# A change to a kernel

A Trainium2 kernel in raw Bass. Each change is traced through the code before it is run; then its result is given, and at the end why.

## The inputs

From the reference program:

~~~python
D_MODEL = 2048
BATCH = 1
SEQ = 256
DEPTH = 2
CHUNK = 64
Q_BLOCK = 128
N_A = DEPTH // 2
N_B = DEPTH - N_A
CONV_E = D_MODEL
CONV_WIDTH = 31
DIFF_HEADS = 8
DIFF_HEAD_DIM = 128
DIFF_QK = DIFF_HEADS * 2 * DIFF_HEAD_DIM
DIFF_V = DIFF_HEADS * 2 * DIFF_HEAD_DIM
EPS = 1e-6
DEPTH_2 = 1
SB_HEADS = 8
SB_HEAD_DIM = 128
SB_WIDTH = SB_HEADS * SB_HEAD_DIM
MLA_HEADS = 8
MLA_NOPE_DIM = 128
MLA_ROPE_DIM = 64
MLA_QK_DIM = MLA_NOPE_DIM + MLA_ROPE_DIM
MLA_V_DIM = 128
MLA_WIDTH = MLA_HEADS * MLA_V_DIM
Q_LORA_RANK = 512
KV_LORA_RANK = 256
ROPE_THETA = 10000.0
D_MIX = SB_WIDTH + MLA_WIDTH
IN_SPLITS = (SB_WIDTH, SB_WIDTH, SB_WIDTH, SB_WIDTH,
             Q_LORA_RANK, KV_LORA_RANK, MLA_ROPE_DIM, MLA_WIDTH)
D_IN = sum(IN_SPLITS)
_drawn_inputs = setup_inputs
def setup_inputs(seed=0):
    out = dict(first_inputs(seed))
    for name, value in second_inputs(seed + 1).items():
        if name != "x":
            out[name + "_2"] = value
    return out
def setup_inputs(seed=0):
    import zlib
    import numpy as np
    out = dict(_drawn_inputs(seed))
    spreads = {}
    factors = {'a_norm_g': 3.519,
     'a_ln_g': 4.238,
     'a_ln_b': 4.827,
     'kv_norm_g': 4.303,
     'k_norm_g': 5.376,
     'b_norm_g': 4.44,
     'b_q_norm_g': 5.962,
     'b_lambda': 4.225,
     'b_subln_g': 21.717,
     'q_norm_w_2': 30.462,
     'kv_norm_w_2': 19.667,
     'pre_norm_w_2': 2.962,
     'post_norm_w_2': 49.4}
    for name, (base, spread) in spreads.items():
        noise = np.random.default_rng([zlib.crc32(name.encode()), seed]).standard_normal(out[name].shape)
        drawn = base * np.exp(spread * noise) if base else spread * noise
        out[name] = __import__('jax').numpy.asarray(drawn.astype(out[name].dtype))
    for name, factor in factors.items():
        out[name] = (out[name] * factor).astype(out[name].dtype)
    return out
~~~

## The kernel

This version passes the check below. Parts that the changes do not touch are left out, as marked.

~~~python
import math
import numpy as np
import concourse.bass as bass
from concourse import mybir
from contextlib import ExitStack
F32 = mybir.dt.float32
F32R = mybir.dt.float32r
ACT = mybir.ActivationFunctionType
ALU = mybir.AluOpType
AX = mybir.AxisListType
P = 128
SEQ = 256
TT = SEQ // P
D = 2048
KT = D // P
NC = 512
# ... lines 17 to 19 left out
DH = 128
ROT = 64
HEADS = 8
# ... lines 23 to 26 left out
CHUNKS = []
# ... lines 28 to 40 left out
for part in ("sb_q", "sb_k", "sb_v", "mla_gate", "sb_gate"):
    CHUNKS += [("w_in_2", IN2[part] + j * NC, NC, UP, "B", 0) for j in range(2)]
CHUNKS += [("w_out_2", j * NC, NC, UP[8:] + UP[:8], "A", 0) for j in range(4)]
C_Z, C_OUT, C_K, C_V, C_Q, C_ZB, C_OUTB = 8, 12, 16, 20, 24, 28, 32
C_CQ, C_CKV, C_QR, C_QN, C_KN, C_VN, C_SBQ, C_SBK, C_SBV, C_MG, C_SG, C_OUT2 = 36, 37, 38, 39, 41, 43, 45, 47, 49, 51, 53, 55
TURNED = set(range(C_QN, C_VN))
BY_HEADS = {C_QR: (DH + ROT, ROT)}
BY_HEADS.update({c: (DH + ROT, DH) for c in range(C_QN, C_KN)})
# ... lines 49 to 55 stand in the diff
        order[2 * i:2 * i + 2] = [2 * n, 2 * n + 1]
# ... lines 57 to 67 stand in the diff
                       + [(g["c"] + c, i) for i in range(at, to) for c in range(2)]
# ... lines 69 to 71 left out
DONE = [max(u for u, (c, _) in enumerate(UNITS) if c == n) + 1 for n in range(NCH)]
# ... lines 73 to 84 stand in the diff
RAW_SLOT = [u % (RAW_WIDE if WIDE_FROM <= u < WIDE_TO else RAW) for u in range(NU)]
LOADS = [2 if c in BY_HEADS else 1 for c, _ in UNITS]
# ... lines 87 to 161 left out
MLA_FROM, MLA_STEP = FIRST[C_SBQ] + 3, 5
# ... lines 163 to 169 left out
EVENTS = [(f"x{j}", "direct") for j in range(8)] + [(f"y{j}", "copy") for j in range(4)]
# ... lines 171 to 187 left out
LO_NO = {n: i for i, n in enumerate([n for n, k in EVENTS if k != "copy"])}
MUL_NO = {n: i for i, n in enumerate([n for n, k in EVENTS if k == "mul"])}
COPY_NO = {n: i for i, n in enumerate([n for n, k in EVENTS if k == "copy"])}
RS = [("x", 2), ("ln", 2), ("x1", 2)] + [(f"k{j}", 8) for j in range(4)] + [(f"q{j}", 8) for j in range(3)]
# ... lines 192 to 198 stand in the diff
                ("b_subln_g", 2), ("q_norm_w_2", 4), ("kv_norm_w_2", 2)):
    ROWS[name] = (sum(k for _, k in ROWS.values()), n)
# ... lines 201 to 212 left out
moments_full moments_ready normed silu_ready x1_ready x1_kept x1_scale_ready x2_ready x2_scale_ready
# ... lines 214 to 219 stand in the diff
s_scores s_soft s_keep s_log s_keep_hi s_keep_lo s_later s_logit s_weight s_masked s_out s_out_copied
d_v_hi d_v_lo d_pt_lo
y_scaled y_squared final_ready tok0_done post_partial post_guess last_scaled last_diag last_full last_ready last_stored""".split()
def hybrid_program(nc, t, out):
    with ExitStack() as ctx:
        def sb(name, shape, dt=F32):
            return ctx.enter_context(nc.sbuf_tensor(name, shape, dt))
        S = {n: ctx.enter_context(nc.semaphore(n)) for n in SEMS}
        with nc.sbuf_tensor("x_res_r", [P, TT, D], F32R) as x_res_r:
            pass
        x_res = sb("x_res", [P, TT, D])
        with nc.sbuf_tensor("tap_products", [P, SUMS + ADDENDS, 4, SEQ], F32) as tap_products:
            pass
        hi = {"B": sb("actB_hi", [P, KT, SEQ], F32R)}
        lo = {"B": sb("actB_lo", [P, KT, SEQ], F32R)}
        with nc.sbuf_tensor("room_a", [P, KT * SEQ], F32) as room_a:
            pass
        hi["A"] = sb("actA_hi", [P, KT, SEQ], F32R)
        lo["A"] = sb("actA_lo", [P, KT, SEQ], F32R)
        with nc.sbuf_tensor("w_raw", [P, RAW_WIDE, 2 * NC], F32) as w_raw:
            pass
        sb("w_raw_room", [P, RAW, 2 * NC])
        with nc.sbuf_tensor("heads_out_r", [P, 4, TT, 2 * DH], F32R) as heads_out_r:
# ... lines 243 to 246 left out
        with nc.sbuf_tensor("stage_r", [P, 2, TT, NC], F32R) as stage_r:
            pass
        stage = sb("stage", [P, 2, TT, NC])
        with nc.sbuf_tensor("work_r", [P, 2, 384], F32R) as work_r:
            pass
        work = sb("work", [P, 2, 384])
        with nc.sbuf_tensor("probs_r", [P, 384], F32R) as probs_r:
            pass
        probs_t = sb("probs_t", [P, 384])
# ... lines 256 to 258 left out
        after = sb("after", [P, P], F32R)
# ... lines 260 to 269 left out
        with nc.sbuf_tensor("aux_r", [P, 14592], F32R) as aux_r:
            pass
        aux = sb("aux", [P, 14592])
        PS = ctx.enter_context(nc.psum_tensor("PS", [P, 8, NC], F32))
# ... lines 274 to 292 left out
        H8 = HEADS * SEQ
        qn_t, kn_t, qr_t = view(0, HEADS, SEQ), view(H8, HEADS, SEQ), view(2 * H8, HEADS, SEQ)
        v_mla, sq_t, sk_t = view(3 * H8, TT, HEADS * DH), view(4 * H8, HEADS, SEQ), view(5 * H8, HEADS, SEQ)
        v_sb, kr_t = view(6 * H8, TT, HEADS * DH), view(7 * H8, SEQ)
# ... lines 297 to 301 left out
        junk = heads_out[:, :, :, :].rearrange("p a b c -> p (a b c)")
# ... lines 303 to 317 left out
        neg_max, sums, recips, neg_r = small(4), small(4), small(4), small(2)
# ... lines 319 to 334 left out
        def gain(name, i):
            r, _ = ROWS[name]
            return gains[:, r + i:r + i + 1]
# ... lines 338 to 344 stand in the diff
            w = CHUNKS[UNITS[u][0]][2]
            if u in KEPT:
                m = KEPT.index(u)
                return (hi["B"].rearrange("p k s -> p (k s)")[:, 2 * w * m:2 * w * (m + 1)],
                        lo["B"].rearrange("p k s -> p (k s)")[:, 2 * w * m:2 * w * (m + 1)])
            n = PART_SLOT[u]
            if n < PARTS:
                return w_hi[:, n, 0:2 * w], w_lo[:, n, 0:2 * w]
            return tuple(w_more[:, 2 * (n - PARTS) + i, :] for i in range(2))
        def bank_pair(i):
            return PS[:, 4 + i, :].rearrange("p (c s) -> p c s", c=2)
        def seven_acts(n):
            return aux[:, KT * SEQ:KT * SEQ + 512 * n].rearrange("p (k t n) -> p k t n", k=2 * n, t=TT)
        def seven_acts_hi(n):
# ... lines 359 to 365 stand in the diff
                room = hi["A"].rearrange("p k s -> p (k s)") if all_r else room_a
# ... lines 367 to 369 left out
        def sum_pair(n, half):
            return sum_room(n, half, False)
# ... lines 372 to 377 stand in the diff
        def joined(c, tok):
# ... lines 379 to 396 left out
        def chunk_done(eng, c):
            eng.wait_ge(S["units_done"], DONE[c])
        def transposed(eng, name):
            eng.wait_ge(S["t_full"], T_NO[name] + 1)
# ... lines 401 to 496 left out
        def _(act):
            n_chain = [0]
            def link(ins):
                n_chain[0] += 1
                ins.then_inc(S["act_chain"], 1)
                act.wait_ge(S["act_chain"], n_chain[0])
# ... lines 503 to 566 left out
            def squares_of_output(c, j):
                for tok in range(TT):
# ... lines 569 to 574 left out
                    if c == NCH - 1:
# ... lines 576 to 580 left out
                        nc.scalar.activation(r["y"], r["ln"], ACT.Exp, scale=-0.5).then_inc(S["post_guess"], 1)
            def evacuate(c, dst, func, scale, w=None, last=True):
                if func in (ACT.Silu, ACT.Sigmoid):
                    want(SILU if func == ACT.Silu else SIGMOID)
                chunk_done(act, c)
                for tok in range(TT):
                    ins = nc.scalar.activation(dst(tok), chunk_bank(c, tok, w), func,
                                               scale=1.0 if scale is None else scale[:, tok:tok + 1])
# ... lines 589 to 598 stand in the diff
            def z_stage(j):
                return stage_at(j) if j < 2 else lambda tok: z_late[:, 2 * (j - 2) + tok, :]
            r_x, r_x1, r_x2 = root["x"]["r"], root["x1"]["r"], root["x2"]["r"]
            want(EXP_LN)
            def x_parts(j):
                hi_parts(f"x{j}", "A", 2 * j, "a_norm_g", tiles=range(2), src=lambda i: x_t[:, 2 * j + i, :])
            split(0)
            split(1)
            x_parts(1)
# ... lines 608 to 623 stand in the diff
                        nc.scalar.activation(qn_t[:, h, :], PS[:, 6, 0:SEQ], ACT.Copy)\
# ... lines 625 to 633 left out
                for g in SEVEN:
# ... lines 635 to 640 stand in the diff
                    n = SEVEN_AT[u + 2]
                    for half in range(2):
# ... lines 643 to 648 stand in the diff
                        nc.scalar.activation(seven_acts_hi(m), seven_sums(aux, m), ACT.Copy)\
                            .then_inc(S["sevens_acts_hi"], 1)
                for n, g in enumerate(SEVEN):
                    if u == DONE[g["c"] + 1] + 1 and g["c"] < C_Q:
                        act.wait_ge(S["sevens_joined"], joins(g["c"] + 1))
                        for tok in range(TT):
                            at = (g["c"] - C_V) * NC
# ... lines 656 to 877 left out
                if s == 0 and c - 1 in TURNED:
# ... lines 879 to 881 left out
                    for i in range(2):
                        at = 4 * (j % 2) + 2 * i
                        ins = nc.scalar.activation(dst[:, at:at + 2, :],
                                                   chunk_bank(c - 1, i).rearrange("p (h n) -> p h n", h=2), ACT.Copy,
                                                   scale=scale)
                    ins.then_inc(S["chunk_read_act"], 1)
# ... lines 888 to 904 stand in the diff
                        act.wait_ge(S["s_scores"], h + 1)
# ... lines 906 to 965 left out
        def _(dve):
# ... lines 967 to 969 left out
            def note(ins):
                n_chain[0] += 1
                ins.then_inc(S["dve_chain"], 1)
                return n_chain[0]
            def link(ins):
                dve.wait_ge(S["dve_chain"], note(ins))
            def split(u):
# ... lines 977 to 979 left out
                if u < HALVED:
# ... lines 981 to 984 left out
                        lo_parts("A", 0, gain_of("a_norm_g", 0), tiles=(1,), src=lambda i: x_t[:, i, :])
                    dve.wait_ge(S["w_hi_ready"], u + 1)
                    V.tensor_tensor(w_lo[:, u, w:2 * w], w_raw[:, u, w:2 * w], w_hi[:, u, w:2 * w].bitcast(F32),
                                    ALU.subtract).then_inc(S["w_lo_ready"], 1)
# ... lines 989 to 992 left out
                V.tensor_tensor(wl, w_raw[:, RAW_SLOT[u], f:2 * w], wh.bitcast(F32), ALU.subtract)\
# ... lines 994 to 999 stand in the diff
                if n >= 2:
                    dve.wait_ge(S["units_done"], [v for v in SEVEN_AT][n - 2] + 2)
# ... lines 1002 to 1004 left out
                V.tensor_tensor(t1_t3, w_raw[:, at + 1, :].rearrange("p (m n) -> p m n", m=2),
                                w_raw[:, at:at + 2, 0:NC], ALU.subtract).then_inc(S["sums_made"], 1)
# ... lines 1007 to 1043 left out
            def finish_sevens(c):
                chunk_done(dve, c)
                dve.wait_ge(S["dve_chain"], n_chain[0])
                first = c == SEVEN[IN_SEVEN[c]]["c"]
                for tok in range(TT):
# ... lines 1049 to 1054 stand in the diff
                dve.wait_ge(S["t_hi_ready"], n_hi[0])
            def lo_parts(which, k0, g, tiles=range(4), done="lo_ready", src=None):
                src = src or (lambda i: bank_pair(i // 2)[:, i % 2, :])
# ... lines 1058 to 1129 left out
                lo_parts("A", 2 * j, gain_of("a_norm_g", 2 * j), tiles=range(2), src=lambda i: x_t[:, 2 * j + i, :])
            dve.wait_ge(S["columns_loaded"], 16)
            dve.wait_ge(S["x0_loaded"], 16)
            V.tensor_scalar(hi["A"][:, 0, :], x_t[:, 0, :], gain("a_norm_g", 0), None, ALU.mult)\
                .then_inc(S["x_first_hi"], 1)
            dve.wait_ge(S["x_first_hi"], 1)
            V.scalar_tensor_tensor(lo["A"][:, 0, :], x_t[:, 0, :], gain("a_norm_g", 0),
                                   hi["A"][:, 0, :].bitcast(F32), ALU.mult, ALU.subtract).then_inc(S["x_first_lo"], 1)
# ... lines 1138 to 1219 left out
            for u, (c, s) in enumerate(UNITS):
                h, b = divmod(u - DIFF_FROM, DIFF_STEP)
                if 0 <= h < HEADS:
# ... lines 1223 to 1242 left out
                    if b == 4:
                        dve.wait_ge(S["d_out"], h + 1)
                        V.tensor_copy(heads_out[:, h % 4, :, :],
                                      PS[:, 7, :].rearrange("p (t n) -> p t n", t=TT))\
                            .then_inc(S["on_ready"], 1)
                    if b == 3:
                        dve.wait_ge(S["d_pt_copied"], h + 1)
                        V.tensor_tensor(d_probs_lo, PS[:, 6, 0:384], probs_r[:, :].bitcast(F32), ALU.subtract)\
# ... lines 1251 to 1261 stand in the diff
                        link(V.reciprocal(recips[:, 0:2], sums[:, 0:2]))
# ... lines 1263 to 1280 left out
                for n, g in enumerate(SEVEN):
                    if u == g["units"][-1] + 2:
# ... lines 1283 to 1290 stand in the diff
                    if u == DONE[g["c"]]:
# ... lines 1292 to 1355 left out
                        ins = V.tensor_tensor(lo["B"][:, at, :], conv[:, at, :], hi["B"][:, at, :].bitcast(F32),
                                              ALU.subtract)
# ... lines 1358 to 1421 left out
                    link(V.tensor_tensor(ckv_scale, root["ckv"]["r"], r_x2, ALU.mult))
# ... lines 1423 to 1428 left out
                    lo_parts("A", 4, gain_of("kv_norm_w_2", 0), tiles=range(2))
# ... lines 1430 to 1481 left out
        def _(pe):
            T = nc.tensor
            def t_free(name):
# ... lines 1485 to 1488 left out
                if kind == "copy":
                    pe.wait_ge(S["t_copied"], COPY_NO[prev] + 1)
                elif kind == "mul":
                    pe.wait_ge(S["t_multiplied"], 2 * MUL_NO[prev] + 2)
                else:
# ... lines 1494 to 1505 stand in the diff
                for f, e, q0 in pieces:
# ... lines 1507 to 1511 left out
            def staged(buf):
                return lambda tok, i: stage_r[:, buf, tok, i * P:(i + 1) * P]
# ... lines 1514 to 1537 left out
            def products(u, toks=range(TT)):
# ... lines 1539 to 1545 stand in the diff
                        pe.wait_ge(S[name], n)
                    else:
                        pe.wait_ge(S["chunk_read_act" if c - 2 not in B_CHUNKS else "y_ready"],
                                   acts_up_to(c - 2) if c - 2 not in B_CHUNKS else (c - 1) // 2)
                pe.wait_ge(S["lo_ready"], LO_NO[source[c, kts[2 * i + 1]]] + 1)
                first, last = i == 0, i == len(kts) // 2 - 1
                opens_last = False
                if c in IN_SEVEN:
                    g = SEVEN[IN_SEVEN[c]]
                    opens_last = c == g["c"] + 1 and i == min(n for n in range(8) if n not in g["quads"])
# ... lines 1556 to 1566 stand in the diff
                        ins = T.matmul(bank, al, wh[:, kk, :], start=False, stop=last and kk == 1)
                if TT - 1 in toks:
                    ins.then_inc(S["units_done"], 1)
                elif u == NU - 1:
# ... lines 1571 to 1577 stand in the diff
                opens, closes = q == 0, q == len(g["quads"]) - 1
                def act_parts(kk, tok):
# ... lines 1580 to 1585 stand in the diff
                    return [part[:, kk * NC:(kk + 1) * NC] for part in split_slot(u)]
                def weight_sums(half, m):
                    return [part[:, m * NC:(m + 1) * NC] for part in (sum_pair_hi(n, half), sum_pair_lo(n, half))]
                def one(bank, a, b, start, stop=False):
                    T.matmul(PS[:, bank, :], a[0], b[0], start=start, stop=False)
                    T.matmul(PS[:, bank, :], a[0], b[1], start=False, stop=False)
                    return T.matmul(PS[:, bank, :], a[1], b[0], start=False, stop=stop)
                def third():
# ... lines 1594 to 1621 stand in the diff
                    ins.then_inc(S["units_done"], 1)
            def turned_products(u):
                c, i = UNITS[u]
                _, _, w, kts, which, k_first = CHUNKS[c]
                pe.wait_ge(S["chunk_read_act"], acts_up_to(c - 2))
                pe.wait_ge(S["lo_ready"], LO_NO[source[c, kts[2 * i + 1]]] + 1)
# ... lines 1628 to 1674 left out
            for u, (c, s) in enumerate(UNITS):
# ... lines 1676 to 1760 left out
                for j in range(2):
                    if u == QU_AT[j]:
                        pe.wait_ge(S["qu_roped"], 1)
                        t_free(f"qu{j}")
                        for pair in range(2):
                            for tok in range(TT):
# ... lines 1767 to 1781 stand in the diff
                    if b == 0:
                        if h:
                            pe.wait_ge(S["m_out_copied"], h)
                        else:
                            pe.wait_ge(S["t_copied"], COPY_NO["qu1"] + 1)
                            pe.wait_ge(S["chunk_read_act"], acts_up_to(C_VN + 1))
                        scores(6, [(qn_t[:, h, :], kn_t[:, h, :]), (qr_t[:, h, :], kr_t[:, :])])\
                            .then_inc(S["m_scores"], 1)
# ... lines 1790 to 1796 stand in the diff
                        T.matmul(PS[:, 6, 0:SEQ], v_mla[:, 0, h * DH:(h + 1) * DH], probs_t[:, 0:SEQ],
# ... lines 1798 to 1801 left out
                if 0 <= h < HEADS:
                    if b == 0:
                        if h:
                            pe.wait_ge(S["s_log"], h)
                        else:
                            pe.wait_ge(S["m_out_copied"], HEADS)
# ... lines 1808 to 1810 left out
                    if b == 2:
# ... lines 1812 to 1817 stand in the diff
                        T.matmul(PS[:, 7, 0:384], after[:, :], keep_lo, start=False, stop=False)
                        T.matmul(PS[:, 7, P:SEQ], neg_ones[:, :], keep_lo[:, SEQ:384], start=False, stop=True)\
                            .then_inc(S["s_later"], 1)
# ... lines 1821 to 1827 stand in the diff
                    T.matmul(PS[:, 7, P:SEQ], v_sb[:, 1, h * DH:(h + 1) * DH], w[:, SEQ:384],
# ... lines 1829 to 1849 left out
def acts_up_to(c):
    return sum(1 for n in range(c + 1) if n not in BY_DVE and n not in B_CHUNKS)
# ... lines 1852 to 1862 left out
    for tok in range(TT):
        dve.wait_ge(S["y_squared"], 2 * j + tok + 1)
        ins = nc.vector.tensor_tensor(yw[:, tok, j * NC:(j + 1) * NC], chunk_bank(c, tok),
                                      post_gain[:, j * NC:(j + 1) * NC], ALU.mult)
# ... lines 1867 to 1898 left out
~~~

## The check

Each version is built for the chip and then run in the instruction-level simulator with its race detector on. The run must end, and the outputs must be finite and agree with the reference within bounds. A version can fail by a data race, a semaphore race, a deadlock, NaN or inf, wrong values, a read of memory that it has not written, or a refusal by the build. The simulator fills memory that was never written with NaN and refuses most reads of bytes that still belong to an earlier tile.

## Change 1, to the kernel above

~~~diff
--- before.py
+++ after.py
@@ -49,7 +49,15 @@
 BY_HEADS.update({c: (2 * DH, DH) for c in range(C_KN, C_SBQ)})
 NCH = len(CHUNKS)
 SEVEN = [dict(c=C_V + 2, which="A", quads=(0, 2, 4, 6), kept=0), dict(c=C_Q, which="B", quads=(3, 5), kept=1)]
-for g in SEVEN:
+LATE = [dict(c=C_SBQ, which="B", quads=(2, 4, 6), col1=(2, 3), col2=(0, 1), more=(4, 5, 7), turned="qu1"),
+        dict(c=C_SBK, which="B", quads=(3, 5), col1=(4, 5), col2=(2, 3), more=(7, 0, 1), turned="sq1"),
+        dict(c=C_SBV, which="B", quads=(3, 5), col1=(0, 1), col2=(4, 5), more=(7, 2, 3), turned="sk1")]
+LATE_BANKS = {}
+for g in LATE:
+    LATE_BANKS[g["c"]], LATE_BANKS[g["c"] + 1] = g["col1"], g["col2"]
+LATE_SUMS = max(len(g["quads"]) for g in LATE)
+LATE_PLAIN = 2 * min(len(g["quads"]) for g in LATE)
+for g in SEVEN + LATE:
     plain = [i for i in range(KT // 2) if i not in g["quads"]]
     order = [0] * KT
     for n, i in enumerate([*g["quads"], *plain]):
@@ -57,11 +65,12 @@
     for c in (g["c"], g["c"] + 1):
         CHUNKS[c] = CHUNKS[c][:3] + (order,) + CHUNKS[c][4:]
 IN_SEVEN = {c: n for n, g in enumerate(SEVEN) for c in (g["c"], g["c"] + 1)}
+IN_LATE = {c: n for n, g in enumerate(LATE) for c in (g["c"], g["c"] + 1)}
 UNITS = [(c, i) for c in range(NCH) for i in range(len(CHUNKS[c][3]) // 2)]
 for first in (C_OUT, C_OUTB):
     n = UNITS.index((first, 0))
     UNITS[n:n + 16] = [(first + c, 2 * g + i) for g in range(4) for c in range(2) for i in range(2)]
-for g in SEVEN:
+for g in SEVEN + LATE:
     n = UNITS.index((g["c"], 0))
     at, to = g["quads"][0], g["quads"][-1] + 1
     UNITS[n:n + 16] = ([(g["c"] + c, i) for c in range(2) for i in range(at)]
@@ -73,12 +82,14 @@
 JUST_DONE = {u: c for c, u in enumerate(DONE)}
 FIRST = [next(u for u, (c, _) in enumerate(UNITS) if c == n) for n in range(NCH)] + [len(UNITS)]
 NU = len(UNITS)
-for g in SEVEN:
+for g in SEVEN + LATE:
     g["units"] = [UNITS.index((g["c"], i)) for i in g["quads"]]
-SEVEN_AT = {u: n for n, u in enumerate(u for g in SEVEN for u in g["units"])}
-BY_PARTS = [n for n, g in enumerate(SEVEN) for _ in g["quads"]]
+SEVEN_AT = {u: n for n, u in enumerate(u for g in SEVEN + LATE for u in g["units"])}
+BY_PARTS = [n for n, g in enumerate(SEVEN + LATE) for _ in g["quads"]]
+LATE_FROM = sum(len(g["quads"]) for g in SEVEN)
 KEEP_PAIRS = [max(len(g["quads"]) for g in SEVEN if g["kept"] == n) for n in range(2)]
 KEEP_AT = [FIRST[C_V + 2] - 8, FIRST[C_Q] - 1]
+LATE_ACTS_AT, LATE_DIFF_AT = DONE[C_CQ - 1] + 3, DONE[C_CQ - 1] + 9
 HALF_SPLIT = {u + 1 for u in SEVEN_AT}
 RAW, RAW_WIDE, PARTS = 4, 6, 3
 WIDE_FROM, WIDE_TO = 0, 100
@@ -192,7 +203,7 @@
 RS += [("o0", 2), ("q3", 8)] + [(f"o{h}", 2) for h in range(1, HEADS)] + [("x2", 2), ("cq", 2), ("ckv", 2)]
 RS_NO = {n: i for i, (n, _) in enumerate(RS)}
 SS_NO = {n: i for i, n in enumerate([n for n, _ in RS if n not in ("x", "ln")])}
-BY_DVE = set(range(C_OUT, C_V)) | set(range(C_Q, C_ZB)) | set(range(C_OUTB, C_CQ)) | set(range(C_OUT2, NCH))
+BY_DVE = set(range(C_SBQ, C_MG)) | set(range(C_OUT, C_V)) | set(range(C_Q, C_ZB)) | set(range(C_OUTB, C_CQ)) | set(range(C_OUT2, NCH))
 ROWS = {}
 for name, n in (("a_norm_g", 16), ("a_ln_g", 16), ("a_ln_b", 16), ("a_dw_b", 16), ("kv_norm_g", 16),
                 ("b_norm_g", 16), ("pre_norm_w_2", 16), ("k_norm_g", 1), ("b_q_norm_g", 1),
@@ -214,6 +225,7 @@
 lam_in lam_exp angle_ready sines_ready
 on_ready
 sevens_whole sevens_acts sevens_acts_hi sevens_acts_lo sums_made sums_hi sums_lo sevens_first sevens_joined sevens_scaled
+late_acts late_acts_hi late_acts_lo late_diff late_diff_hi late_diff_lo late_first late_joined late_done
 d_scores d_negmax d_exp d_probs d_pt d_pt_copied d_out d_gated
 cq_scaled ckv_scaled kr_staged kr_roped qu_roped
 m_scores m_negmax m_exp m_probs m_pt m_pt_copied m_out m_out_copied
@@ -338,7 +350,8 @@
         def act_hi(which, k):
             return hi[which][:, k, :]
         def chunk_bank(c, tok, w=None):
-            return PS[:, 2 * (c % 2) + tok, 0:(w or CHUNKS[c][2])]
+            bank = LATE_BANKS[c][tok] if c in LATE_BANKS else 2 * (c % 2) + tok
+            return PS[:, bank, 0:(w or CHUNKS[c][2])]
         def w_view(ring, slot, w):
             return ring[:, slot, 0:2 * w].rearrange("p (k n) -> p k n", k=2)
         def split_slot(u):
@@ -359,7 +372,34 @@
             return aux_r[:, KT * SEQ:KT * SEQ + 512 * n].rearrange("p (m q n) -> p m q n", m=4, q=n)
         def seven_sums(room, n):
             return room[:, KT * SEQ + 2048:KT * SEQ + 2048 + 512 * n].rearrange("p (m q n) -> p m q n", m=4, q=n)
+        def flat_a(part):
+            return part["A"].rearrange("p k s -> p (k s)")
+        def late_sums(part):
+            return flat_a(part)[:, 2 * NC * 2:2 * NC * 2 + 512 * LATE_SUMS]\
+                .rearrange("p (m q n) -> p m q n", m=4, q=LATE_SUMS)
+        def late_diffs(lo_part):
+            more = (lo if lo_part else hi)
+            at, n = 4 * NC + 512 * LATE_SUMS, KT - LATE_PLAIN - 8
+            return [aux_r[:, 6 * H8 + lo_part * 8 * P:6 * H8 + (lo_part + 1) * 8 * P],
+                    flat_a(more)[:, at:at + n * P]]
+        def late_diff(lo_part, k):
+            d = k - LATE_PLAIN
+            return late_diffs(lo_part)[d // 8][:, d % 8 * P:(d % 8 + 1) * P]
+        def late_join(g, half, tok):
+            if g["c"] == C_SBV:
+                return junk[:, (2 * half + tok) * NC:(2 * half + tok + 1) * NC]
+            return stage[:, half, tok, :]
+        def late_out(g, half, tok):
+            if g["c"] == C_SBV:
+                return v_sb[:, tok, half * NC:(half + 1) * NC]
+            return stage[:, half, tok, :]
         def sum_room(n, half, all_r):
+            if n >= LATE_FROM:
+                if n % 2 == 0:
+                    return (flat_a(hi) if all_r else room_a)[:, half * 2 * NC:(half + 1) * 2 * NC]
+                late = LATE[BY_PARTS[n] - len(SEVEN)]["c"]
+                at = (1 + half) * H8 if late == C_SBV else 5 * H8 + half * 2 * NC
+                return (aux_r if all_r else aux)[:, at:at + 2 * NC]
             if n % 2:
                 return (aux_r if all_r else aux)[:, (3 * KT * SEQ + half * 2 * NC):(3 * KT * SEQ + (half + 1) * 2 * NC)]
             if SEVEN[BY_PARTS[n]]["c"] >= C_Q:
@@ -372,6 +412,8 @@
         def sum_pair_lo(n, half):
             return sum_room(n, half, True)
         def sum_pair_hi(n, half):
+            if n >= LATE_FROM and n % 2 == 0:
+                return flat_a(lo)[:, half * 2 * NC:(half + 1) * 2 * NC]
             if n % 2:
                 return heads_out_r[:, 2 * half:2 * half + 2, :, :].rearrange("p a b c -> p (a b c)")
             return stage_r[:, half, :, :].rearrange("p a b -> p (a b)")
@@ -589,10 +631,11 @@
                 if last:
                     ins.then_inc(S["chunk_read_act"], 1)
                 return ins
-            def copy_pairs(name, dst, scale, n=2):
+            def copy_pairs(name, dst, scale, banks=(4, 5)):
                 transposed(act, name)
-                for i in range(n):
-                    ins = nc.scalar.activation(dst(i), bank_pair(i), ACT.Copy, scale=scale)
+                for i, bank in enumerate(banks):
+                    ins = nc.scalar.activation(dst(i), PS[:, bank, :].rearrange("p (c s) -> p c s", c=2), ACT.Copy,
+                                               scale=scale)
                 ins.then_inc(S["t_copied"], 1)
             def stage_at(i):
                 return lambda tok: stage[:, i, tok, :]
@@ -608,16 +651,9 @@
             for u, (c, s) in enumerate(UNITS):
                 h, b = divmod(u - MLA_FROM, MLA_STEP)
                 if 0 <= h < HEADS:
-                    if b == 0:
-                        act.wait_ge(S["m_negmax"], h + 1)
-                        for tok, (f, e) in enumerate(((0, 128), (128, 384))):
-                            ins = nc.scalar.activation(work[:, h % 2, f:e], PS[:, 6, f:e], ACT.Exp,
-                                                       bias=neg_max[:, tok:tok + 1],
-                                                       accum_out=sums[:, tok:tok + 1])
-                        ins.then_inc(S["m_exp"], 1)
                     if b == 2:
                         act.wait_ge(S["m_pt"], h + 1)
-                        nc.scalar.activation(probs_t[:, :], PS[:, 7, 0:384], ACT.Copy)\
+                        nc.scalar.activation(probs_t[:, :], PS[:, 6, 0:384], ACT.Copy)\
                             .then_inc(S["m_pt_copied"], 1)
                     if b == 3:
                         act.wait_ge(S["m_out"], h + 1)
@@ -635,6 +671,15 @@
                     if u == g["units"][-1] + 2:
                         act.wait_ge(S["units_done"], u)
                         nc.scalar.activation(joined(g["c"], 0), PS[:, 4, :], ACT.Copy).then_inc(S["sevens_first"], 1)
+                for n, g in enumerate(LATE):
+                    if u == g["units"][-1] + 2:
+                        act.wait_ge(S["units_done"], u)
+                        if n < 2:
+                            transposed(act, "sq1" if n else "ckv")
+                        for tok in range(TT):
+                            ins = nc.scalar.activation(late_join(g, 0, tok), PS[:, g["more"][0], :], ACT.Copy,
+                                                       scale=r_x2[:, tok:tok + 1])
+                        ins.then_inc(S["late_first"], 1)
                 for v in splits_at(u):
                     split(v)
                 if u + 2 in SEVEN_AT:
@@ -643,6 +688,33 @@
                         act.wait_ge(S["sums_made"], 2 * n + half + 1)
                         nc.scalar.activation(sum_pair_hi(n, half), sum_pair(n, half), ACT.Copy)\
                             .then_inc(S["sums_hi"], 1)
+                h, b = divmod(u - MLA_FROM, MLA_STEP)
+                if 0 <= h < HEADS and b == 0:
+                    act.wait_ge(S["m_negmax"], h + 1)
+                    for tok, (f, e) in enumerate(((0, 128), (128, 384))):
+                        ins = nc.scalar.activation(work[:, h % 2, f:e], PS[:, 6, f:e], ACT.Exp,
+                                                   bias=neg_max[:, tok:tok + 1],
+                                                   accum_out=sums[:, tok:tok + 1])
+                    ins.then_inc(S["m_exp"], 1)
+                if u == LATE_ACTS_AT + 3:
+                    act.wait_ge(S["late_acts"], 1)
+                    chunk_done(act, C_CQ - 1)
+                    nc.scalar.activation(flat_a(hi)[:, 4 * NC:4 * NC + 512 * LATE_SUMS],
+                                         aux[:, 5 * H8:5 * H8 + 512 * LATE_SUMS], ACT.Copy)\
+                        .then_inc(S["late_acts_hi"], 1)
+                if u == LATE_DIFF_AT + 3:
+                    act.wait_ge(S["late_diff"], 1)
+                    at = 0
+                    for part in late_diffs(0):
+                        n = part.shape[-1]
+                        ins = nc.scalar.activation(part, aux[:, 4 * H8 + at:4 * H8 + at + n], ACT.Copy)
+                        at += n
+                    ins.then_inc(S["late_diff_hi"], 1)
+                for i, (m, dst, scale) in enumerate((("sq", sq_t, float(DH ** -0.5)), ("sk", sk_t, 1.0))):
+                    for j in range(2):
+                        if u == FIRST[LATE[i + 1]["c"]] + 2 + j:
+                            copy_pairs(f"{m}{j}", lambda b: dst[:, 4 * j + 2 * b:4 * j + 2 * b + 2, :], scale,
+                                       LATE[i]["col2"])
                 for n, m in enumerate(KEEP_PAIRS):
                     if u == KEEP_AT[n] + 3:
                         act.wait_ge(S["sevens_acts"], n + 1)
@@ -888,17 +960,6 @@
                 if s == 0 and C_VN < c <= C_SBQ:
                     j = c - C_VN - 1
                     evacuate(c - 1, lambda tok: v_mla[:, tok, j * NC:(j + 1) * NC], ACT.Copy, None)
-                for m, c0, dst, scale in (("sq", C_SBQ, sq_t, float(DH ** -0.5)), ("sk", C_SBK, sk_t, 1.0)):
-                    if s == 0 and c0 < c <= c0 + 2:
-                        j = c - c0 - 1
-                        transposed(act, "ckv" if m == "sq" else f"sq{j}")
-                        evacuate(c - 1, stage_at(j), ACT.Copy, r_x2)
-                    if s == 2 and c0 < c <= c0 + 2:
-                        j = c - c0 - 1
-                        copy_pairs(f"{m}{j}", lambda i: dst[:, 4 * j + 2 * i:4 * j + 2 * i + 2, :], scale)
-                if s == 0 and C_SBV < c <= C_SBV + 2:
-                    j = c - C_SBV - 1
-                    evacuate(c - 1, lambda tok: v_sb[:, tok, j * NC:(j + 1) * NC], ACT.Copy, r_x2)
                 h, b = divmod(u - SB_FROM, SB_STEP)
                 if 0 <= h < HEADS:
                     if b == 0:
@@ -994,6 +1055,10 @@
                     .then_inc(S["w_lo_ready"], 1)
             def differences(u):
                 n, at = SEVEN_AT[u], RAW_SLOT[u]
+                if n == LATE_FROM:
+                    chunk_done(dve, C_SBQ - 1)
+                if n >= LATE_FROM:
+                    dve.wait_ge(S["m_scores"], min(max(u - 3 - MLA_FROM, 0) // MLA_STEP, HEADS))
                 assert RAW_SLOT[u + 1] == at + 1
                 for v in (u, u + 1):
                     dve.wait_ge(S[f"w{RAW_SLOT[v]}_loaded"], RAW_LOADED[v])
@@ -1049,6 +1114,71 @@
                     ins = V.tensor_tensor(joined(c, tok), chunk_bank(c, tok), joined(c + 1 if first and tok else c, tok),
                                           ALU.add)
                 ins.then_inc(S["sevens_joined"], 1)
+            def late_acts(step):
+                n = 128 * LATE_SUMS
+                a = aux[:, 4 * H8:4 * H8 + 4 * n].rearrange("p (k t n) -> p k t n", t=TT, n=P)
+                a11, a12, a21, a22 = a[:, 0::2, 0, :], a[:, 1::2, 0, :], a[:, 0::2, 1, :], a[:, 1::2, 1, :]
+                sums_of = aux[:, 5 * H8:5 * H8 + 4 * n]
+                s1, s2, s3, s4 = (sums_of[:, i * n:(i + 1) * n].rearrange("p (q n) -> p q n", n=P) for i in range(4))
+                if step == 0:
+                    dve.wait_ge(S["lo_ready"], LO_NO["v3"] + 1)
+                    dve.wait_ge(S["on_ready"], HEADS)
+                    link(V.tensor_tensor(aux[:, 4 * H8:4 * H8 + 4 * n].rearrange("p (k s) -> p k s", s=SEQ),
+                                         hi["B"][:, 0:2 * LATE_SUMS, :].bitcast(F32),
+                                         lo["B"][:, 0:2 * LATE_SUMS, :].bitcast(F32), ALU.add))
+                if step == 1:
+                    link(V.tensor_tensor(s1, a21, a22, ALU.add))
+                    V.tensor_tensor(s3, a11, a21, ALU.subtract)
+                if step == 2:
+                    link(V.tensor_tensor(s2, s1, a11, ALU.subtract))
+                    V.tensor_tensor(s4, a12, s2, ALU.subtract).then_inc(S["late_acts"], 1)
+                if step == 4:
+                    dve.wait_ge(S["late_acts_hi"], 1)
+                    V.tensor_tensor(flat_a(lo)[:, 4 * NC:4 * NC + 4 * n], sums_of,
+                                    flat_a(hi)[:, 4 * NC:4 * NC + 4 * n].bitcast(F32), ALU.subtract)\
+                        .then_inc(S["late_acts_lo"], 1)
+            def late_differences(step):
+                n = KT - LATE_PLAIN
+                d, rest = (aux[:, at:at + P * n].rearrange("p (k n) -> p k n", n=P) for at in (4 * H8, 5 * H8))
+                if step < 2:
+                    part = (lo if step else hi)["B"][:, LATE_PLAIN:KT, :].bitcast(F32)
+                    if step:
+                        dve.wait_ge(S["late_acts_lo"], 1)
+                    link(V.tensor_tensor(rest if step else d, part[:, :, 0:P], part[:, :, P:SEQ], ALU.subtract))
+                if step == 2:
+                    V.tensor_tensor(d, d, rest, ALU.add).then_inc(S["late_diff"], 1)
+                if step == 4:
+                    dve.wait_ge(S["late_diff_hi"], 1)
+                    at = 0
+                    for part, part_hi in zip(late_diffs(1), late_diffs(0)):
+                        w = part.shape[-1]
+                        ins = V.tensor_tensor(part, aux[:, 4 * H8 + at:4 * H8 + at + w], part_hi.bitcast(F32),
+                                              ALU.subtract)
+                        at += w
+                    ins.then_inc(S["late_diff_lo"], 1)
+            def join_late(n, g):
+                r0, r1 = (r_x2[:, tok:tok + 1] for tok in range(TT))
+                j00, j01, j10, j11 = (late_join(g, half, tok) for half in range(2) for tok in range(TT))
+                _, second, third = (PS[:, bank, :] for bank in g["more"])
+                dve.wait_ge(S["late_first"], n + 1)
+                note(V.scalar_tensor_tensor(j10, second, r0, j00, ALU.mult, ALU.add))
+                link(V.scalar_tensor_tensor(j01, second, r1, j01, ALU.mult, ALU.add))
+                V.scalar_tensor_tensor(j11, third, r1, j01, ALU.mult, ALU.add).then_inc(S["late_joined"], 1)
+            def finish_late(g, half):
+                r0, r1 = (r_x2[:, tok:tok + 1] for tok in range(TT))
+                j00, _, j10, j11 = (late_join(g, i, tok) for i in range(2) for tok in range(TT))
+                first, second = (PS[:, bank, :] for bank in g["col2" if half else "col1"])
+                chunk_done(dve, g["c"] + (1 if half or g["c"] == C_SBV else 0))
+                dve.wait_ge(S["dve_chain"], n_chain[0])
+                dve.wait_ge(S["late_joined"], LATE.index(g) + 1)
+                if half == 0:
+                    V.scalar_tensor_tensor(late_out(g, 0, 0), first, r0, j00, ALU.mult, ALU.add)
+                    ins = V.scalar_tensor_tensor(late_out(g, 0, 1), second, r1, j11, ALU.mult, ALU.add)
+                else:
+                    link(V.scalar_tensor_tensor(j10, second, r0, j10, ALU.mult, ALU.add))
+                    V.scalar_tensor_tensor(late_out(g, 1, 0), first, r0, j10, ALU.mult, ALU.add)
+                    ins = V.scalar_tensor_tensor(late_out(g, 1, 1), second, r1, j11, ALU.mult, ALU.add)
+                ins.then_inc(S["late_done"], 1)
             n_hi = [0]
             def hi_bank():
                 n_hi[0] += 1
@@ -1251,11 +1381,6 @@
                             .then_inc(S["d_pt_lo"], 1)
                 h, b = divmod(u - MLA_FROM, MLA_STEP)
                 if 0 <= h < HEADS:
-                    if b == 0:
-                        dve.wait_ge(S["m_scores"], h + 1)
-                        V.reduce_max(neg_max[:, 0:1], PS[:, 6, 0:128], AX.X, negate=True)
-                        V.reduce_max(neg_max[:, 1:2], PS[:, 6, 128:384], AX.X, negate=True)\
-                            .then_inc(S["m_negmax"], 1)
                     if b == 1:
                         m = h % 2
                         dve.wait_ge(S["m_exp"], h + 1)
@@ -1283,8 +1408,22 @@
                         join_sevens(n, g, 0)
                 if JUST_DONE.get(u) in IN_SEVEN:
                     finish_sevens(JUST_DONE[u])
+                for n, g in enumerate(LATE):
+                    if u == g["units"][-1] + 2:
+                        join_late(n, g)
+                    for half in range(2):
+                        if u == DONE[g["c"] + (1 if half or g["c"] == C_SBV else 0)]:
+                            finish_late(g, half)
                 for v in splits_at(u):
                     split(v)
+                h, b = divmod(u - MLA_FROM, MLA_STEP)
+                if 0 <= h < HEADS and b == 0:
+                    dve.wait_ge(S["m_scores"], h + 1)
+                    V.reduce_max(neg_max[:, 0:1], PS[:, 6, 0:128], AX.X, negate=True)
+                    V.reduce_max(neg_max[:, 1:2], PS[:, 6, 128:384], AX.X, negate=True)\
+                        .then_inc(S["m_negmax"], 1)
+                late_acts(u - LATE_ACTS_AT)
+                late_differences(u - LATE_DIFF_AT)
                 for n in range(2):
                     seven_of_acts(n, u - KEEP_AT[n])
                 for n, g in enumerate(SEVEN):
@@ -1494,12 +1633,12 @@
                     pe.wait_ge(S["lo_ready"], LO_NO[prev] + 1)
             def turn(out, src):
                 return T.transpose(out.bitcast(F32R), src, ident_r[:, :])
-            def transpose_chunk(name, src, tiles=range(4)):
+            def transpose_chunk(name, src, banks=(4, 5)):
                 t_free(name)
-                for i in tiles:
+                for i in range(4):
                     for tok in range(TT):
                         at = (i % 2) * SEQ + tok * P
-                        ins = turn(PS[:, 4 + i // 2, at:at + P], src(tok, i))
+                        ins = turn(PS[:, banks[i // 2], at:at + P], src(tok, i))
                 ins.then_inc(S["t_full"], 1)
             pieces = [(0, P, 0), (P, 3 * P, P)]
             def scores(bank, pairs):
@@ -1539,7 +1678,10 @@
                 c, i = UNITS[u]
                 _, _, w, kts, which, k_first = CHUNKS[c]
                 if i == 0 and c >= 2:
-                    if c - 2 in IN_SEVEN:
+                    if c - 2 in IN_LATE:
+                        n, second = divmod(c - C_SBK, 2)
+                        pe.wait_ge(S["late_done" if second else "late_joined"], 2 * n + 1 if second else n + 1)
+                    elif c - 2 in IN_SEVEN:
                         pe.wait_ge(S["sevens_joined"], joins(c - 2))
                     elif c - 2 in BY_DVE:
                         name, n = dve_reads(c - 2)
@@ -1556,11 +1698,16 @@
                 name_lo, n_lo = LO_READY[u]
                 pe.wait_ge(S[name_lo], n_lo)
                 wh, wl = (part.rearrange("p (k n) -> p k n", k=2) for part in split_slot(u))
+                second_late = c in IN_LATE and c != LATE[IN_LATE[c]]["c"]
+                if second_late:
+                    pe.wait_ge(S["late_diff_lo"], 1)
                 for kk in range(2):
                     k = k_first + kts[2 * i + kk]
                     for tok in toks:
                         ah = hi[which][:, k, tok * P:(tok + 1) * P]
                         al = lo[which][:, k, tok * P:(tok + 1) * P]
+                        if second_late and tok == 0:
+                            ah, al = late_diff(0, k), late_diff(1, k)
                         bank = chunk_bank(c, tok)
                         T.matmul(bank, ah, wh[:, kk, :], start=(first or opens_last and tok == 1) and kk == 0, stop=False)
                         T.matmul(bank, ah, wl[:, kk, :], start=False, stop=False)
@@ -1571,7 +1718,11 @@
                     ins.then_inc(S["tok0_done"], 1)
             def seven_products(u):
                 c, i = UNITS[u]
-                g = SEVEN[IN_SEVEN[c]]
+                late = c in IN_LATE
+                g = LATE[IN_LATE[c]] if late else SEVEN[IN_SEVEN[c]]
+                banks = (g["more"][0], *g["col1"], g["col2"][0], g["col2"][1], *g["more"][1:]) if late else \
+                    (4, 0, 1, 2, 7, 5, 6)
+                bank1, bank2, bank4, bank3, bank5, bank6, bank7 = banks
                 second = c - g["c"]
                 n, q = SEVEN_AT[u - second], g["quads"].index(i)
                 kts, which = CHUNKS[c][3], g["which"]
@@ -1580,6 +1731,8 @@
                     k = kts[2 * i + kk]
                     return [part[which][:, k, tok * P:(tok + 1) * P] for part in (hi, lo)]
                 def act_sums(m):
+                    if late:
+                        return [late_sums(part)[:, m - 1, q, :] for part in (hi, lo)]
                     pairs = KEEP_PAIRS[g["kept"]]
                     return [part[:, m - 1, q, :] for part in (seven_acts_hi(pairs), seven_sums(aux_r, pairs))]
                 def weight_parts(kk):
@@ -1594,28 +1747,34 @@
                     v = u + 1 - second
                     name_lo, n_lo = LO_READY[v]
                     pe.wait_ge(S[name_lo], n_lo)
-                    return one(2, act_sums(4), [part[:, NC:2 * NC] for part in split_slot(v)], i == 0)
+                    return one(bank3, act_sums(4), [part[:, NC:2 * NC] for part in split_slot(v)], i == 0)
                 name_lo, n_lo = LO_READY[u]
                 if not second:
                     if i == 0:
                         pe.wait_ge(S["chunk_read_act"], acts_up_to(c - 2))
-                    if opens:
+                    if opens and late:
+                        pe.wait_ge(S["on_ready"], HEADS)
+                        pe.wait_ge(S["t_copied"], COPY_NO[g["turned"]] + 1)
+                        pe.wait_ge(S["late_acts_lo"], 1)
+                        if IN_LATE[c]:
+                            pe.wait_ge(S["late_done"], 2 * IN_LATE[c])
+                    elif opens:
                         pe.wait_ge(S["t_copied"], COPY_NO["k3"] + 1)
                         pe.wait_ge(S["sevens_acts_lo"], g["kept"] + 1)
                     pe.wait_ge(S["lo_ready"], LO_NO[source[c, kts[2 * i + 1]]] + 1)
                     pe.wait_ge(S[name_lo], n_lo)
-                    one(4, act_parts(0, 0), weight_parts(0), opens, closes)
-                    one(0, act_parts(1, 0), weight_parts(1), i == 0)
+                    one(bank1, act_parts(0, 0), weight_parts(0), opens, closes)
+                    one(bank2, act_parts(1, 0), weight_parts(1), i == 0)
                     pe.wait_ge(S["sums_lo"], 2 * n + 1)
-                    one(7, act_sums(1), weight_sums(0, 0), opens, closes)
-                    ins = one(6, act_sums(3), weight_sums(0, 1), opens, closes)
+                    one(bank5, act_sums(1), weight_sums(0, 0), opens and not late, closes and not late)
+                    ins = one(bank7, act_sums(3), weight_sums(0, 1), opens, closes)
                     if i:
                         ins = third()
                     ins.then_inc(S["units_done"], 1)
                 else:
                     pe.wait_ge(S["sums_lo"], 2 * n + 2)
-                    one(5, act_sums(2), weight_sums(1, 0), opens, closes)
-                    ins = one(1, act_parts(1, 1), weight_sums(1, 1), i == 0)
+                    one(bank6, act_sums(2), weight_sums(1, 0), opens, closes)
+                    ins = one(bank4, act_parts(1, 1), weight_sums(1, 1), i == 0)
                     if i == 0:
                         pe.wait_ge(S["chunk_read_act"], acts_up_to(c - 2))
                         ins = third()
@@ -1767,15 +1926,16 @@
                                 at, f = pair * SEQ + tok * P, (2 * j + pair) * P
                                 ins = turn(PS[:, 4, at:at + P], qu_stage_r[:, tok, f:f + P])
                         ins.then_inc(S["t_full"], 1)
-                for m, c0 in (("sq", C_SBQ), ("sk", C_SBK)):
-                    if s == 2 and c0 < c <= c0 + 2:
-                        j = c - c0 - 1
-                        pe.wait_ge(S["chunk_read_act"], acts_up_to(c - 1))
-                        transpose_chunk(f"{m}{j}", staged(j))
+                for i, m in enumerate(("sq", "sk")):
+                    for j in range(2):
+                        if u == FIRST[LATE[i + 1]["c"]] + 2 + j:
+                            pe.wait_ge(S["late_done"], 2 * i + 2)
+                            transpose_chunk(f"{m}{j}", staged(j), LATE[i]["col2"])
                 for m, c0 in (("mg", C_MG), ("sg", C_SG)):
                     if u in HG_AT[m]:
                         j = HG_AT[m].index(u)
                         pe.wait_ge(S["chunk_read_act"], acts_up_to(c0 + j))
+                        pe.wait_ge(S["late_done"], 2 * len(LATE))
                         transpose_chunk(f"{m}{j}", staged(j))
                 h, b = divmod(u - MLA_FROM, MLA_STEP)
                 if 0 <= h < HEADS:
@@ -1790,7 +1950,7 @@
                     if b == 2:
                         pe.wait_ge(S["m_probs"], h + 1)
                         for i in range(3):
-                            ins = turn(PS[:, 7, i * P:(i + 1) * P], work_r[:, h % 2, i * P:(i + 1) * P])
+                            ins = turn(PS[:, 6, i * P:(i + 1) * P], work_r[:, h % 2, i * P:(i + 1) * P])
                         ins.then_inc(S["m_pt"], 1)
                     if b == 3:
                         pe.wait_ge(S["m_pt_copied"], h + 1)
@@ -1812,6 +1972,8 @@
                         pe.wait_ge(S["s_keep_hi"], h + 1)
                         if h:
                             pe.wait_ge(S["s_out_copied"], h)
+                        else:
+                            pe.wait_ge(S["late_joined"], len(LATE))
                         T.matmul(PS[:, 7, 0:384], after[:, :], keep_hi, start=True, stop=False)
                         T.matmul(PS[:, 7, P:SEQ], neg_ones[:, :], keep_hi[:, SEQ:384], start=False, stop=False)
                         pe.wait_ge(S["s_keep_lo"], h + 1)
@@ -1821,7 +1983,7 @@
                 h, b = divmod(u - SB_FROM - SB_STEP, SB_STEP)
                 if 0 <= h < HEADS and b == 1:
                     pe.wait_ge(S["s_masked"], h + 1)
-                    pe.wait_ge(S["chunk_read_act"], acts_up_to(C_SBV + 1))
+                    pe.wait_ge(S["late_done"], 2 * len(LATE))
                     w = sb_weight(h)
                     T.matmul(PS[:, 7, 0:SEQ], v_sb[:, 0, h * DH:(h + 1) * DH], w[:, 0:SEQ],
                              start=True, stop=False)
~~~

### Trace

1. Hunks in order.
- `LATE`, `LATE_BANKS`, `IN_LATE`, `UNITS`, `SEVEN_AT`: the seven-product scheme is extended to chunks 45 to 50 (C_SBQ=45, C_SBK=47, C_SBV=49).
- `BY_DVE` gains 45 to 50; nine `late_*` semaphores are added.
- `chunk_bank` follows `LATE_BANKS`. New views lie in actA, aux, stage and junk.
- ACT: `copy_pairs` takes banks; the MLA exp moves below the splits; `late_first`, `late_acts_hi`, `late_diff_hi` and the sq/sk copies are added; the evacuations of 45 to 50 go.
- DVE: `differences` gains waits; `late_acts`, `late_differences`, `join_late`, `finish_late` are added; the MLA max moves.
- PE: bank-free waits, difference operands for token 0, late bank tuples, moved sq/sk transposes, MLA transposes from bank 7 to bank 6, new SB waits.

2. Unit order. LATE[0] has quads (2,4,6). Offsets 0 to 3 are plain units i=0,1 of both chunks; 4 to 13 interleave i=2..6. Quad units start at 4, 8 and 12, so the join is at 14. Unit i=7 remains for each chunk. LATE[1] and LATE[2] have quads (3,5): six plain units, quad starts at +6 and +10, join at +12. `LATE_FROM` = 4+2 = 6, so n is 6,7,8 / 9,10 / 11,12.

3. Is the algebra right? The tuple unpacks as bank1=more0, bank2=col1[0], bank4=col1[1], bank3=col2[0], bank5=col2[1], bank6=more1, bank7=more2. ACT writes P1·r0 and P1·r1. `join_late` forms j10=(P1+P6)r0, j01=(P1+P6)r1, j11=j01+P7·r1. `finish_late` gives out00=P1+P2, out01=j11+bank4, out10=j10+bank5+bank3, out11=j11+bank5. These are the four Winograd outputs. Plain units add to bank5 with token 1, and out10 adds bank5 too; therefore token 0 must carry a0−a1, which `late_diff(0, k), late_diff(1, k)` supplies. (a0−a1)w + a1w = a0w holds.

4. Does bank5 ever open? `one(bank5, ..., opens and not late, closes and not late)` passes start=False. The plain unit i=0 of chunk c+1 precedes every quad, and its `start=(first ...) and kk == 0` opens both col2 banks. Banks 2, 3 and 4 open the same way. Banks 1, 6 and 7 use `opens`. Unit i=7 is plain in every group and closes the rest. The Trainium skill's PSUM page says a start clears the whole bank's bits on its quadrants; here there is one start per bank and group.

5. Bank handover. Chunk 45 takes 2,3 and 46 takes 0,1, both after chunks 43 and 44 via `chunk_read_act`. Chunk 47 takes 4,5 and waits `late_joined` 1, after P1 and P6 of LATE[0] are read. Chunk 48 takes 2,3 and waits `late_done` 1. Chunk 49 takes 0,1: `late_joined` 2. Chunk 50 takes 4,5: `late_done` 3. Chunk 51 takes 2,3: `late_joined` 3. Chunk 52 takes 0,1: `late_done` 5. Each value is the reader of those banks.

6. Transposes. sq goes into (0,1) after `late_done` 2; LATE[1] reuses 0,1 as `more` only after `t_copied` for "sq1". sk goes into (2,3) after `late_done` 4; LATE[2] waits "sk1". LATE[0] waits "qu1" for banks 4,5. mg waits `late_done` 6 for 4,5. MLA now keeps to bank 6: its transpose waits `m_probs`, after max and exp; its output matmul waits `m_pt_copied`. Bank 7 passes from LATE[2] to SB under `late_joined` 3.

7. actA room, 4096 columns. Sums take 0:2048; late sums take 2048:2048+1536=3584; differences take 3584:3584+4·128=4096. It fits exactly, in hi and lo alike. Columns 2048 up are written after `chunk_done(act, C_CQ - 1)`. The cq/ckv operands: the printed line places ckv at k=4,5, inside 0:1536; `if n == LATE_FROM: chunk_done(dve, C_SBQ - 1)` protects them. Even n reuse is guarded by the printed n−2 `units_done` wait.

8. aux room, H8=2048. Staging uses 4H8 and 5H8, 1536 columns each. `late_differences` step 1 overwrites 5H8 only after `late_acts_lo`. Difference hi and lo parts take 6H8 to 7H8, the v_sb bytes. Could `finish_late` write v_sb while chunk 50 still reads them? For C_SBV both halves wait for chunk c+1, which closes that. LATE_PLAIN=4, so k runs 4 to 15: d=0..7 in aux, 8..11 in actA, matching the copy order.

9. n=11 puts its sums at H8 and 2H8, over kn_t and qr_t heads 0 to 3. Its unit is FIRST[45]+38 and MLA_FROM is +3, so the wait is (38−3−3)//5 = 6 scores. Six finished heads cover the four overwritten. n=7 and n=9 use 5H8 before sk is copied there.

10. stage and junk. LATE[1] overwrites stage while sq transposes may read it? ACT first runs `transposed(act, "sq1")`, and `join_late` follows `late_first`. For LATE[2] the join lies in junk, which is heads_out, where n=11 kept its high sums; `units_done` at units[-1]+2 shows those matmuls finished. Other users of junk stand in omitted lines.

11. Same-engine chains on DVE. In `join_late` the `link` precedes the read of j01, and `finish_late` waits `dve_chain` and `late_joined`. In half 1 the rewritten j10 is linked. `late_acts` links s1 before s2 and s2 before s4. s3 has no increment of its own, but the later s4 on the strict FIFO raises `late_acts` for ACT, and DVE returns through `late_acts_hi`. The step 2 sum in `late_differences` reads two linked results.

12. Deadlock? DVE at iteration u waits at most for units up to u−1, and weight splits run ahead. `late_first` waits `units_done` u. PE's MLA steps in unit u−1 need ACT and DVE steps from earlier iterations. The `m_scores` wait for n=11 is made at +35 and needs head 5, issued at +28. The moved max and exp now follow splits, so they do not hold up later weights. The sq transposes at +18 and +19 need `late_done` 2, raised at +16. No cycle appears, although `v3`'s exact iteration is unprinted.

13. Removed evacuations took `chunk_read_act` increments away; `BY_DVE` drops the same six chunks from `acts_up_to`, and the v_sb reader now waits `late_done` 6. Operands: each `scalar_tensor_tensor` has one PSUM tensor and one SBUF tensor, legal for VectorE. The raw-slot assertion needs u%4≠3; quad offsets are all even, and the base depends on partly omitted chunk lists.

14. No fault was found. The riskiest access is n=11's write over kn_t and qr_t, closed by `dve.wait_ge(S["m_scores"], min(max(u - 3 - MLA_FROM, 0) // MLA_STEP, HEADS))`. The remaining doubt is aliasing and event order in omitted lines. The forecast is a pass.

Verdict before the run: it passes the check (chance of passing: 76 in 100).

### Result

The version deadlocked.

~~~text
DeadlockException: Deadlock detected!
simulate(): machine quiescent with 38 timeline(s) still parked — deadlock:
  core 0 I-1231: parked on SemWait { wait: SyncWait { sync_type: semaphore, id: 125, ant_name: Some("units_done"), wait_mode: sem_ge_imm, wait_value: Some(4), wait_reg: None }, receive_overhead_ns: 8 }
  core 0 I-3696: parked on SemWait { wait: SyncWait { sync_type: semaphore, id: 187, ant_name: Some("late_acts_lo"), wait_mode: sem_ge_imm, wait_value: Some(1), wait_reg: None }, receive_overhead_ns: 7 }
  core 0 I-7383: parked on SemWait { wait: SyncWait { sync_type: semaphore, id: 140, ant_name: Some("w_lo_ready"), wait_mode: sem_ge_imm, wait_value: Some(4), wait_reg: None }, receive_overhead_ns: 29 }
[cut]
~~~

## Trying a fix

The waits on `units_done` 4 and `w_lo_ready` 4 belong to the start of the run, yet `late_acts_lo` 1 is awaited beside them. PE would meet that wait only in the late group. The early one is on DVE. `late_differences(u - LATE_DIFF_AT)` runs at every unit, so its step begins negative. `if step < 2:` accepts that, and `if step:` then waits for `late_acts_lo`. Only step 4 of `late_acts` raises it, much later in the same DVE program. DVE therefore stops at u=0, the low weight parts stop with it, and no further units finish. The added `step < 2` set this off. A repair has to give the test its lower bound; dropping the wait would leave negative steps overwriting 4H8 and 5H8. The other branches of both helpers test equality and need no bound.

~~~diff
--- before.py
+++ after.py
@@ -1141,5 +1141,5 @@
                 n = KT - LATE_PLAIN
                 d, rest = (aux[:, at:at + P * n].rearrange("p (k n) -> p k n", n=P) for at in (4 * H8, 5 * H8))
-                if step < 2:
+                if 0 <= step < 2:
                     part = (lo if step else hi)["B"][:, LATE_PLAIN:KT, :].bitcast(F32)
                     if step:
~~~

Before `LATE_DIFF_AT` the helper now emits nothing, and its step 1 follows `late_acts` step 4 by three iterations, so `late_acts_lo` has a producer ahead of the wait. The stray writes to 4H8 and 5H8 vanish too. The patch adds no space or semaphore count. The risk is that the early stop hid a second fault: aliases of junk, stage or aux in omitted lines, or the place of `v3` in the order. A pass is somewhat more likely than not. Chance of passing: 72 in 100.

The patched version passed the check.

The patched version passed, which confirms the missing lower bound; it was not run on a chip. The patch cures the fault and takes back nothing of the change: steps 0 and 1 are emitted as the change wrote them. One point in the try is false. It says negative steps write "4H8 and 5H8", but in that branch `rest if step else d` sends every nonzero step to `rest`, at 5H8; there only step 0 writes 4H8.

## Why change 1 failed

The rule, from the code and the message, is that a wait cannot be met by an increment queued behind it on the same engine. Before the change the VectorE loop had no call of `late_differences`, so no such wait stood in its first trip. A chip would hang too (not run); the Trainium skill's page on hangs lists unsatisfiable semaphore waits as a cause.

The trace in hindsight. Step 12 went wrong. Its bound "DVE at iteration u waits at most for units up to u−1" does not cover a wait on `late_acts_lo`, and "No cycle appears" is false: the step never ran `late_differences` at the first trip. Step 14 was false with it, because it found no fault and left its remaining doubt to omitted lines, while the fault stood in the printed diff. Steps 8 and 11 treated the function as having only its intended steps, 0, 1, 2 and 4.

Step 11 also closed the path from s3 to `late_acts` on VectorE's strict FIFO. The patched version keeps those lines, and the race detector raised nothing there.

The bank bookkeeping of steps 3 to 6 and the count of six scores in step 9 hold on recount.

To carry over. When a helper is called in every loop trip with `u` minus a start, evaluate each of its conditions at u=0: a one-sided `step < 2` and a bare `if step:` both accept negative steps, and a wait emitted there can precede its own engine's increment.
